# A change to a kernel

A Trainium2 kernel in raw Bass. Each change is traced through the code before it is run; then its result is given, and at the end why.

## The inputs

From the reference program:

~~~python
D_MODEL = 1024
BATCH = 1
SEQ = 256
DEPTH = 1
DEC_BATCH = 8
DEC_SEQ = 4
PAST_LEN = 256
PAGE_SIZE = 128
HEAD_DIM = 64
MIX_WIDTH = D_MODEL
SB_WIDTH = MIX_WIDTH // 2
NSA_WIDTH = MIX_WIDTH - SB_WIDTH
H_SB = SB_WIDTH // HEAD_DIM
H_NSA = NSA_WIDTH // HEAD_DIM
KV_GROUPS = 2
HPG = H_NSA // KV_GROUPS
COMP_BLOCK = 32
COMP_STRIDE = 16
COMP_HID = 128
SEL_BLOCK = 64
TOP_N = 8
WINDOW = 512
Q_BLOCK = 128
PEER_HEADS = 8
N_KEYS = 128
N_EXPERTS = N_KEYS * N_KEYS
PEER_TOPK = 16
D_KEY = 256
TOK_CHUNK = 256
ALPHA = (2.0 * DEPTH) ** 0.25
BETA = (8.0 * DEPTH) ** -0.25
LN_EPS = 1e-5
NEG = -1e30
FORCE = 1e4
SCALE = HEAD_DIM ** -0.5
OFF_SBKV = SB_WIDTH
OFF_QB = 3 * SB_WIDTH
OFF_NSAKV = OFF_QB + NSA_WIDTH
OFF_WIN = OFF_NSAKV + 4 * KV_GROUPS * HEAD_DIM
OFF_GATE = OFF_WIN + 2 * KV_GROUPS * HEAD_DIM
IN_COLS = OFF_GATE + 3 * H_NSA
kernel_name = 'hybrid_stickbreak_nsa_peer_step'
_drawn_inputs = setup_inputs
def setup_inputs(seed: int = 0) -> dict:
    key = jax.random.key(seed)
    ks = jax.random.split(key, 20)
    nrm = lambda k, shape, scale: jax.random.normal(k, shape, jnp.float32) * scale
    n_pages = PAST_LEN // PAGE_SIZE
    n_used = DEC_BATCH * n_pages
    n_pool = n_used + max(1, n_used // 4)
    win_buf = min(WINDOW, PAST_LEN)
    page_table = jax.random.permutation(ks[0], n_pool)[:n_used].reshape(DEC_BATCH, n_pages).astype(jnp.int32)
    return {
        'x_prompt': nrm(ks[1], (BATCH, SEQ, D_MODEL), 1.0),
        'x_sample': nrm(ks[2], (DEC_BATCH, DEC_SEQ, D_MODEL), 1.0),
        'cache_sb_kv': nrm(ks[3], (DEPTH, n_pool, PAGE_SIZE, 2, H_SB, HEAD_DIM), 1.0),
        'cache_nsa_kv': nrm(ks[4], (DEPTH, n_pool, PAGE_SIZE, 4, KV_GROUPS, HEAD_DIM), 1.0),
        'cache_win_kv': nrm(ks[5], (DEPTH, DEC_BATCH, win_buf, 2, KV_GROUPS, HEAD_DIM), 1.0),
        'page_table': page_table,
        'w_in': nrm(ks[6], (DEPTH, D_MODEL, IN_COLS), D_MODEL ** -0.5),
        'cmp_pe': nrm(ks[7], (DEPTH, 2, COMP_BLOCK, HEAD_DIM), 0.1),
        'cmp_w1': nrm(ks[8], (DEPTH, 2, COMP_BLOCK, HEAD_DIM, COMP_HID), (COMP_BLOCK * HEAD_DIM) ** -0.5),
        'cmp_w2': nrm(ks[9], (DEPTH, 2, COMP_HID, HEAD_DIM), COMP_HID ** -0.5),
        'mix_norm_g': 1.0 + nrm(ks[10], (DEPTH, MIX_WIDTH), 0.02),
        'w_out': nrm(ks[11], (DEPTH, MIX_WIDTH, D_MODEL), BETA * MIX_WIDTH ** -0.5),
        'ln1_g': 1.0 + nrm(ks[12], (DEPTH, D_MODEL), 0.02),
        'ln1_b': nrm(ks[13], (DEPTH, D_MODEL), 0.02),
        'peer_w_q': nrm(ks[14], (DEPTH, D_MODEL, PEER_HEADS * D_KEY), D_MODEL ** -0.5),
        'peer_sub_keys': nrm(ks[15], (DEPTH, PEER_HEADS, 2, N_KEYS, D_KEY // 2), (D_KEY // 2) ** -0.5),
        'peer_u': nrm(ks[16], (DEPTH, N_EXPERTS, D_MODEL), D_MODEL ** -0.5),
        'peer_v': nrm(ks[17], (DEPTH, N_EXPERTS, D_MODEL), BETA),
        'ln2_g': 1.0 + nrm(ks[18], (DEPTH, D_MODEL), 0.02),
        'ln2_b': nrm(ks[19], (DEPTH, D_MODEL), 0.02),
    }
def setup_inputs(seed=0):
    import zlib
    import numpy as np
    out = dict(_drawn_inputs(seed))
    spreads = {}
    factors = {}
    for name, (base, spread) in spreads.items():
        noise = np.random.default_rng([zlib.crc32(name.encode()), seed]).standard_normal(out[name].shape)
        drawn = base * np.exp(spread * noise) if base else spread * noise
        out[name] = __import__('jax').numpy.asarray(drawn.astype(out[name].dtype))
    for name, factor in factors.items():
        out[name] = (out[name] * factor).astype(out[name].dtype)
    return out
~~~

## The kernel

This version passes the check below. Parts that the changes do not touch are left out, as marked.

~~~python
from contextlib import ExitStack
import numpy as np
import concourse.bass as bass
from concourse import mybir
F32 = mybir.dt.float32
F32R = mybir.dt.float32r
BF16 = mybir.dt.bfloat16
I32 = mybir.dt.int32
U32 = mybir.dt.uint32
ALU = mybir.AluOpType
ACT = mybir.ActivationFunctionType
AX = mybir.AxisListType.X
D = 1024
KD = D // 128
# ... lines 15 to 17 left out
T = TP + NB * TS
TOK = [(0, 128), (128, 128), (256, 32)]
PAST = 256
# ... lines 21 to 29 left out
KA, VA, QB, CK, SK, SV, WK, WV, GT = 4, 8, 12, 16, 18, 19, 20, 21, 22
# ... lines 31 to 37 left out
def constants():
# ... lines 39 to 43 left out
    c["negones"] = -np.ones((128, 128))
    c["ones"] = np.ones((128, 128))
# ... lines 46 to 63 left out
    tab = np.zeros((128, 2, PAST + 32))
    slope = np.array(SLOPES)[rh][:, None]
    for w in range(2):
        b = w * 4 + R // 32
        tab[:, w, :PAST] = -slope * (PAST + rt[:, None] - np.arange(PAST)[None, :])
        nb, nt = np.arange(32) // 4, np.arange(32) % 4
        ok = (nb[None, :] == b[:, None]) & (nt[None, :] <= rt[:, None])
        tab[:, w, PAST:] = np.where(ok, -slope * (rt[:, None] - nt[None, :]), -BIG)
    c["stab"] = tab.reshape(128, -1)
    c["sctab"] = -slope * (PAST + rt[:, None] - cpos[None, :])
# ... lines 74 to 89 left out
    last = ["ident", "ones", "iota", "rowoff", "rowlen"]
# ... lines 91 to 97 left out
NLIVE = sum(CONST[n][1] for n in ("ident", "ones", "iota", "rowoff", "rowlen"))
def trunk(nc, xT, w_in, w_gate, w_out, w_q, keysT, uT, v, w1, pe_cmp, w2, vecs, cache_sb, cache_nsa,
# ... lines 100 to 102 left out
    with ctx:
# ... lines 104 to 118 left out
        vec = at("vec", [128, 5, KD], bump(5 * KD))
# ... lines 120 to 137 left out
        sqb = kvs[:, 0:KD, 512:512 + T]
# ... lines 139 to 143 left out
        o_hi = at("o_hi", [128, KD, T], o, F32R)
        o_lo = at("o_lo", [128, KD, T], o + KD * T, F32R)
# ... lines 146 to 148 left out
        spb = at("spb", [128, 2, 2, PAST + 32], o + VA * T)
        srow = at("srow", [128, T], o)
        rrow = at("rrow", [128, T], o + T)
        o += ZT * T
        oT = at("oT", [128, KD, T], o)
# ... lines 154 to 230 left out
        ps = ctx.enter_context(nc.psum_tensor("ps", [128, 8, 512], F32))
        def k(name, rows=128):
            a, n = CONST[name]
            return con[0:rows, a:a + n]
        def sem(name):
            return ctx.enter_context(nc.semaphore(name))
        con_in, small_in, pt_in, cmp_in, nsk_in, win_in, keys_in = map(
            sem, ("con_in", "small_in", "pt_in", "cmp_in", "nsk_in", "win_in", "keys_in"))
        x_in = [sem(f"x_in{q}") for q in range(4)]
        kv_in = [sem(f"kv_in{q}") for q in range(4)]
        x_h, x_l, o_h, o_l = map(sem, ("x_h", "x_l", "o_h", "o_l"))
        full = [sem(f"ring_full{r}") for r in range(4)]
        gate_mm, z_sb, v_mm, v_sb, gate_sb, q_ready, cmp_ready, zero_done = map(sem, (
            "gate_mm", "z_sb", "v_mm", "v_sb", "gate_sb", "q_ready", "cmp_ready", "zero_done"))
        pe_zero, ch_mm, ch_sb, ckv_mm, ckv_sb = map(sem, ("pe_zero", "ch_mm", "ch_sb", "ckv_mm", "ckv_sb"))
        sb_qk, sb_zc, sb_ln, sb_sp, sb_tri, sb_arg, sb_w, sb_pv, sb_o = map(sem, (
            "sb_qk", "sb_zc", "sb_ln", "sb_sp", "sb_tri", "sb_arg", "sb_w", "sb_pv", "sb_o"))
        ss_half, ss_qk, ss_ln, ss_sp, ss_tri, ss_arg, ss_w, ss_pv, ss_o = map(sem, (
            "ss_half", "ss_qk", "ss_ln", "ss_sp", "ss_tri", "ss_arg", "ss_w", "ss_pv", "ss_o"))
        nc_qk, nc_s, nc_e, nc_p, nc_t, nc_pt = map(sem, ("nc_qk", "nc_s", "nc_e", "nc_p", "nc_t", "nc_pt"))
        np_qk, np_s, np_e, np_p, np_t, np_pt, np_pv, np_o = map(sem, (
            "np_qk", "np_s", "np_e", "np_p", "np_t", "np_pt", "np_pv", "np_o"))
        ns_qk, ns_r, ns_t, ns_s, ns_e, ns_p, ns_tb, ns_pt, ns_pv, ns_o = map(sem, (
            "ns_qk", "ns_r", "ns_t", "ns_s", "ns_e", "ns_p", "ns_tb", "ns_pt", "ns_pv", "ns_o"))
        rm_sq, rm_mm, rm_sd, rm_on = map(sem, ("rm_sq", "rm_mm", "rm_sd", "rm_on"))
        m_pre = sem("m_pre")
        ln_mm, ln_c, ln_sq, ln_v, ln_sd, ln_g, ln_h = map(sem, (
            "ln_mm", "ln_c", "ln_sq", "ln_v", "ln_sd", "ln_g", "ln_h"))
        h_h, h_l, q_sb, s_mm, s_sb = map(sem, ("h_h", "h_l", "q_sb", "s_mm", "s_sb"))
        part_hi, w_mm = map(sem, ("part_hi", "w_mm"))
        part_lo = [sem(f"part_lo{r}") for r in range(4)]
        rt_exp_in, rt_exp, rt_pick, rt_t, rt_slot = map(sem, ("rt_exp_in", "rt_exp", "rt_pick", "rt_t", "rt_slot"))
        u_act, one_ready, g_mm, g_sb = map(sem, ("u_act", "one_ready", "g_mm", "g_sb"))
        spill = [sem(f"spill{r}") for r in range(2)]
        a_full = [sem(f"a_full{r}") for r in range(4)]
        y_mul, y_h, y_l, h_sum = map(sem, ("y_mul", "y_h", "y_l", "h_sum"))
        dve_link, act_link = map(sem, ("dve_link", "act_link"))
        out_y, out_kv, out_win = map(sem, ("out_y", "out_kv", "out_win"))
        N_IN, N_OUT, N_Q = GT, KD, 16
        AT_OUT, AT_Q = N_IN, N_IN + N_OUT
# ... lines 271 to 275 left out
        def place(n):
            return n % 4 if n < AT_U + U_ALONE else 4 + n % 2
        block = ctx.enter_context(nc.Block())
        @block.sync
        def _(sp):
            def load(n, src):
                if n >= 4:
                    sp.wait_ge(part_lo[n % 4], 2 * (n // 4))
                sp.dma_start(ring[:, n % 4, :], src).then_inc(full[n % 4], 16)
            load(0, w_in[0])
            for q in range(4):
# ... lines 287 to 293 stand in the diff
                load(AT_OUT + n, w_out[n])
            for n in range(N_Q):
                load(AT_Q + n, w_q[n])
            tile = lambda t, i, r: t[bass.ds(4 * i + r, 1)].rearrange("a p c -> (a p) c")
            def store(r, act_done, dst):
                sp.wait_ge(u_act, act_done)
                sp.dma_start(dst, u_out[:, r % 2, :]).then_inc(spill[r % 2], 16)
            for n in range(8):
                load(AT_U + n, uT[n])
# ... lines 303 to 327 left out
            for c in range(0, KD, 2):
                sp.wait_ge(ln_h, c + 2)
                sp.dma_start(y_out[:, c:c + 2, :], sqb[:, c:c + 2, :]).then_inc(out_y, 16)
# ... lines 331 to 334 left out
        def _(pool):
# ... lines 336 to 342 left out
            pool.dma_start(vec[:, :, :], vecs).then_inc(small_in, 16)
# ... lines 344 to 358 left out
            pool.dma_start(win_out[:, 0:PAST - TS, :], win_rows[:, TS:PAST, :]).then_inc(out_win, 16)
            pool.wait_ge(z_sb, 4 + ZT)
# ... lines 361 to 363 left out
            pool.dma_start(win_out[:, PAST - TS:PAST, 0:128], knat[:, :]).then_inc(out_win, 16)
            pool.dma_start(win_out[:, PAST - TS:PAST, 128:256], vnat[0:32, 2, 5, :]).then_inc(out_win, 16)
# ... lines 366 to 370 left out
        def _(pe):
            mm = nc.tensor.matmul
            ident = k("ident")
            pe.sem_inc(g_mm, 2)
# ... lines 375 to 380 left out
            def project(slot, x, bank, lows, between=lambda kd: None, kds=range(KD), x_low=None):
                for kd in kds:
                    if x_low is not None:
                        pe.wait_ge(x_low, kd + 1)
                    if kd % 4 == 0:
                        pe.wait_ge(lows[0], lows[1 + kd // 4])
                    ins = parts(slot, x[0][:, kd, :], x[1][:, kd, :], kd, bank, kd == 0, kd == KD - 1)
                    if kd % 4 == 3:
                        ins.then_inc(w_mm, 1)
                    between(kd)
            def halves(i, n):
                return part_lo[n % 4], 2 * i + (2 * (n // 4) + 1), 2 * i + (2 * (n // 4) + 2)
            x_parts, o_parts, h_parts = (x_hi, x_lo), (o_hi, o_lo), (h_hi, h_lo)
            with pe.Fori(0, 5) as i:
                for r in range(4):
                    pe.wait_ge(z_sb, 4 * i + r + 1)
                    project(r, x_parts, r, halves(i, r), x_low=None if r else x_l)
            for c in range(20, N_IN):
                pe.wait_ge(z_sb, c + 1)
                project(c % 4, x_parts, c % 4, halves(0, c))
            pe.wait_ge(small_in, 16 * 4)
            pe.wait_ge(z_sb, GT + 1)
# ... lines 403 to 406 left out
            pe.wait_ge(z_sb, 4 + ZT)
# ... lines 408 to 500 left out
            def ns_scores(br, keys_of):
                for b in range(NB):
                    rows = slice(b % 4 * 32, b % 4 * 32 + 32)
                    out = ps[rows, NS[br][b // 4], 0:PAST]
                    mm(out, qbd_b[:, b, :], keys_of(b), start=True, stop=True)
                for w in range(2):
                    ins = mm(ps[:, NS[br][w], PAST:PAST + 32], qbd_b[:, 4 * w:4 * w + 4, :],
# ... lines 508 to 527 left out
            ns_scores(1, lambda b: winkv[:, b, 0:PAST]).then_inc(ns_qk, 1)
# ... lines 529 to 536 left out
            def np_scores(n):
# ... lines 538 to 541 left out
                elif n == 0:
                    pe.wait_ge(ns_s, 1)
# ... lines 544 to 572 left out
                ins.then_inc(np_pv, 1)
            def ss_values(n):
                hp = n // 2
                if n % 2 == 0:
                    mm(ps[:, 7, hp * 64:(hp + 1) * 64], vnat[0:32, 2, hp, :], wb[0:32, 512 + hp * 64:576 + hp * 64],
                       start=True, stop=False)
                for b in range(n % 2 * 4, n % 2 * 4 + 4):
                    for p in range(2):
                        c = hp * 64 + b * 8
                        ins = mm(ps[:, 7, c:c + 8], kvs[:, 2 * b + p, 512 + hp * 128:640 + hp * 128],
# ... lines 583 to 598 stand in the diff
            pe.wait_ge(np_s, 8)
            for w in range(2):
                for br in range(2):
                    for p in range(2):
                        nc.tensor.transpose(ps[:, 2 + br, p * 256 + w * 128:p * 256 + (w + 1) * 128],
                                            spb[:, br, w, p * 128:(p + 1) * 128], ident)
                    nc.tensor.transpose(ps[0:32, 0, br * 256 + w * 128:br * 256 + (w + 1) * 128],
# ... lines 606 to 611 stand in the diff
                for br in range(2):
                    mm(ps[:, 4 + w, 0:128], ptns[:, br, w * 128:(w + 1) * 128], vnat[0:32, 2, 4 + br, :],
                       start=br == 0, stop=False)
                for b in range(4 * w, 4 * w + 4):
                    out = ps[b % 4 * 32:b % 4 * 32 + 32, 4 + w, 0:128]
                    for p in range(2):
                        c = slice(p * 256 + b * 32, p * 256 + (b + 1) * 32)
                        mm(out, ptss[:, 0, c], nsk[:, 2 * b + p, 128:256], start=False, stop=False)
# ... lines 620 to 639 stand in the diff
            def norm_sums(n, x):
                for c in range(KD):
                    pe.wait_ge(m_pre, KD * n + c + 1)
                    ins = mm(ps[:, 0, 0:T], k("ones"), x[:, c, :], start=c == 0, stop=c == KD - 1)
                ins.then_inc(ln_mm, 1)
                for c in range(KD):
                    pe.wait_ge(ln_sq, KD * n + c + 1)
                    ins = mm(ps[:, 1, 0:T], k("ones"), sqb[:, c, :], start=c == 0, stop=c == KD - 1)
                ins.then_inc(ln_v, 1)
            norm_sums(0, xTs)
# ... lines 650 to 656 left out
            for c in range(2):
                project((AT_Q + c) % 4, h_parts, c, halves(0, AT_Q + c), x_low=h_l)
            pe.wait_ge(keys_in, 16)
            with pe.Fori(0, 3) as i:
                for r in range(4):
                    scores(r, keys[:, bass.ds(4 * i + r, 1), :], 4 * i + (4 + r + 1), 4 * i + r + 1)
                    pe.wait_ge(q_sb, 4 * i + r + 3)
                    project((AT_Q + r + 2) % 4, h_parts, (r + 2) % 4, halves(i, AT_Q + r + 2))
            for c in (12, 13):
                scores(c % 4, keys[:, c, :], 4 + c + 1, c + 1)
                project((AT_Q + c + 2) % 4, h_parts, (c + 2) % 4, halves(0, AT_Q + c + 2))
            for r in range(4):
# ... lines 669 to 672 left out
                project((AT_U + r) % 4, h_parts, r, halves(0, AT_U + r))
            def experts_up(first, last):
                with pe.Fori(first, last) as i:
                    for r in range(4):
                        pe.wait_ge(u_act, 4 * i + r + 1)
                        project((AT_U + r) % 4, h_parts, r, halves(i, AT_U + r))
# ... lines 679 to 687 left out
            with pe.Fori(0, T // 32) as i:
                for r in range(4):
# ... lines 690 to 702 left out
                    project(4 + r % 2, h_parts, r, halves(i, AT_U + U_ALONE + r), pair)
# ... lines 704 to 713 left out
            for r in range(4):
                experts_down(r, halves(0, AT_V + r), r + 1, r == 0, False)
            with pe.Fori(1, NE // 4 - 1) as i:
                for r in range(4):
                    experts_down(r, halves(i, AT_V + r), 4 * i + r + 1, False, False)
            for r in range(4):
                experts_down(r, halves(0, AT_V + NE - 4 + r), NE - 3 + r, False, r == 3)
            norm_sums(1, yT)
        @block.scalar
        def _(act):
            A = nc.scalar.activation
            done = [0]
            def link(ins):
                done[0] += 1
                ins.then_inc(act_link, 1)
                act.wait_ge(act_link, done[0])
            def high(ring_slot, arrived, slot, half=None, used=None):
                act.wait_ge(full[ring_slot], arrived)
                if used is not None:
                    act.wait_ge(w_mm, used)
                x = slice(0, D) if half is None else slice(half * D // 2, (half + 1) * D // 2)
# ... lines 735 to 747 stand in the diff
                    nc.scalar.copy(zT[:, bass.ds(4 * i + r, 1), :], ps[:, r:r + 1, 0:T]).then_inc(z_sb, 1)
                    high(r, 16 * i + 32, r)
            for c in range(16, N_IN):
                act.wait_ge(w_mm, 2 * (c + 1))
                nc.scalar.copy(zT[:, c, :], ps[:, c % 4, 0:T]).then_inc(z_sb, 1)
                if c + 4 < N_IN:
                    high_of(c + 4)
            act.wait_ge(gate_mm, 1)
            nc.scalar.copy(zT[0:24, GT, :], ps[0:24, 2, 0:T]).then_inc(z_sb, 1)
            for tt, (t0, n) in enumerate(TOK):
                a, b = (4, 6, 0)[tt], (5, 7, 1)[tt]
                act.wait_ge(v_mm, tt + 1)
                nc.scalar.copy(vnat[0:n, tt, 0:4, :], ps[0:n, a, :].rearrange("p (a b) -> p a b", b=128))
                nc.scalar.copy(vnat[0:n, tt, 4:6, :], ps[0:n, b, 0:256].rearrange("p (a b) -> p a b", b=128))
                if tt == 2:
                    nc.scalar.copy(knat[:, :], ps[0:n, b, 256:384])
                A(gnat[0:n, tt, :], ps[0:n, b, 384:408], ACT.Exp, scale=-1.0).then_inc(v_sb, 1)
            def sb_soft(h):
# ... lines 766 to 769 left out
                nc.scalar.copy(zb[:, x], ps[:, 1 + h % 2, 0:384])
                ins = A(lb[:, x], ps[:, 1 + h % 2, 0:384], ACT.Abs)
                ins.then_inc(sb_zc, 1)
                act.wait_ge(sb_zc, h + 1)
                link(A(lb[:, x], lb[:, x], ACT.Exp, scale=-1.0))
                A(lb[:, x], lb[:, x], ACT.Ln, bias=1.0).then_inc(sb_ln, 1)
            def sb_exp(h):
# ... lines 777 to 780 left out
                A(wb[:, x], ab[:, x], ACT.Exp).then_inc(sb_w, 1)
            def hidden(j):
                act.wait_ge(ch_mm, j + 1)
                link(nc.scalar.copy(cb[:, j:j + 1], ps[:, 5 + j, 2 * NSEQ * NC_:2 * NSEQ * NC_ + 1]))
                A(hdn[:, j, :], ps[:, 5 + j, 0:2 * NSEQ * NC_], ACT.Gelu_apprx_tanh,
# ... lines 786 to 791 left out
            nc.scalar.copy(ckT[:, :, :], ps[:, 7, 0:NSEQ * NC_].rearrange("p (s n) -> p s n", n=NC_)).then_inc(ckv_sb, 1)
            act.wait_ge(ckv_mm, 2)
            for m in range(3):
                w = min(4, NSEQ - 4 * m)
                ins = nc.scalar.copy(cv[:, 4 * m:4 * m + w, :],
# ... lines 797 to 806 left out
            for rows, c, b in parts:
                w = c.stop - c.start
                nc.scalar.copy(zb[rows, c], ps[rows, b, 0:w])
                link(A(lb[rows, c], ps[rows, b, 0:w], ACT.Abs))
            for rows, c, b in parts:
                link(A(lb[rows, c], lb[rows, c], ACT.Exp, scale=-1.0))
            for rows, c, b in parts:
                ins = A(lb[rows, c], lb[rows, c], ACT.Ln, bias=1.0)
            ins.then_inc(ss_ln, 1)
            act.wait_ge(nc_s, 1)
            A(sc_[:, :, :], sc_[:, :, :], ACT.Exp).then_inc(nc_e, 1)
            act.wait_ge(ss_arg, 1)
            act.wait_ge(sb_pv, 8)
            for rows, c, b in parts:
                ins = A(wb[rows, c], ab[rows, c], ACT.Exp)
            ins.then_inc(ss_w, 1)
            act.wait_ge(nc_t, 1)
            for m in range(4):
                ins = nc.scalar.copy(ptc[:, 2 * m:2 * m + 2, :], ps[0:NC_, 3 + m, :].rearrange("p (h t) -> p h t", t=256))
            ins.then_inc(nc_pt, 1)
            def np_exp(n):
                act.wait_ge(np_s, n + 1)
                x = (n % 2) * 16
                for br in range(2):
                    for tt, c in enumerate((slice(0, 128), slice(128, 384))):
                        y = x + 2 * br + tt
                        ins = A(pb[:, n % 2, br, c], pb[:, n % 2, br, c], ACT.Exp, bias=sm[:, y:y + 1],
# ... lines 834 to 836 left out
            for n in range(8):
                if n + 1 < 8:
                    np_exp(n + 1)
                if n == 1:
                    act.wait_ge(ns_s, 1)
                    for w in range(2):
                        for br in range(2):
                            y = 64 + 2 * br + w
                            A(spb[:, br, w, :], spb[:, br, w, :], ACT.Exp, bias=sm[:, y:y + 1], accum_out=sm[:, y + 8:y + 9])
                        y = 64 + 4 + w
                        ins = A(ssc[:, w, :], ssc[:, w, :], ACT.Exp, bias=sm[:, y:y + 1], accum_out=sm[:, y + 8:y + 9])
                    ins.then_inc(ns_e, 1)
                act.wait_ge(np_t, n + 1)
# ... lines 850 to 875 stand in the diff
                act.wait_ge(rm_on, c + 1)
                nc.scalar.copy(o_hi[:, c, :], oT[:, c, :]).then_inc(o_h, 1)
            for n in range(AT_OUT, AT_Q):
                high_of(n + 4, 2 * AT_OUT + 4 + n - AT_OUT + 1 if n < AT_OUT + 4 else 2 * (n + 1))
            def norm_act(n, x, b, out, done):
                for c in range(KD):
                    act.wait_ge(ln_c, KD * n + c + 1)
                    A(sqb[:, c, :], x[:, c, :], ACT.Square).then_inc(ln_sq, 1)
                act.wait_ge(ln_sd, 2 * n + 1)
                A(srow[:, :], srow[:, :], ACT.Sqrt).then_inc(ln_sd, 1)
                for c in range(KD):
                    act.wait_ge(ln_g, KD * n + c + 1)
                    A(out[:, c, :], x[:, c, :], ACT.Identity, bias=vec[:, b, c:c + 1]).then_inc(done, 1)
# ... lines 889 to 891 left out
            act.sem_inc(q_sb, 4)
            act.sem_inc(s_sb, 4)
            def scores_out(c):
                act.wait_ge(s_mm, c + 1)
                nc.scalar.copy(sT[:, 0:2, c, :], ps[:, 4 + c % 4, 0:256].rearrange("p (t k) -> p t k", k=128))
                nc.scalar.copy(sT[0:32, 2, c, :], ps[0:32, 4 + c % 4, 256:384]).then_inc(s_sb, 1)
            for m in range(N_Q):
# ... lines 899 to 901 left out
                nc.scalar.copy(qT[:, m % 4, :], ps[:, m % 4, 0:T]).then_inc(q_sb, 1)
                high_of(AT_Q + m + 4)
                if m >= 2:
                    scores_out(m - 2)
            act.sem_inc(u_act, 4)
            act.sem_inc(g_sb, 4)
            def gelu(i, r, first=0):
# ... lines 909 to 911 left out
                A(u_out[:, r % 2, :], ps[:, r, 0:T], ACT.Gelu_apprx_tanh).then_inc(u_act, 1)
            def gelu_then_high(i, r, first=0):
# ... lines 914 to 916 left out
                high(slot, 16 * i + value, place(n))
# ... lines 918 to 925 left out
            for tt, (t0, n) in enumerate(TOK):
                A(pick[0:n, tt, 2, :], pick[0:n, tt, 2, :], ACT.Exp).then_inc(rt_exp, 1)
            for r in range(8):
                if r == 4:
                    for c in range(3):
                        act.wait_ge(rt_t, c + 1)
                        nc.scalar.copy(slotT[:, c, :], ps[:, 4 + c, 0:T]).then_inc(rt_slot, 1)
# ... lines 933 to 936 left out
            with act.Fori(0, T // 32) as i:
                for r in range(4):
                    slot, value = filled(AT_U + U_ALONE + r + 2)
                    for half in range(2):
# ... lines 941 to 944 left out
                        nc.scalar.copy(gates[:, :, bass.ds(32 * i + (8 * r + 4 * half), 4)],
                                       ps[:, 4 + (2 * r + half) % 4, :].rearrange("p (t j) -> p j t", j=128)
                                       ).then_inc(g_sb, 1)
            def high_y(r, ready, used=None):
# ... lines 949 to 951 left out
                nc.scalar.copy(y_hi[:, r % 2, :], a_in[:, r % 4, :]).then_inc(y_h, 1)
# ... lines 953 to 966 left out
            norm_act(1, yT, 4, sqb, ln_h)
        @block.vector
        def _(dve):
            V = nc.vector
            done = [0]
            def link(ins):
                done[0] += 1
                ins.then_inc(dve_link, 1)
                dve.wait_ge(dve_link, done[0])
            def low(highs, ring_slot, slot, half=None):
                dve.wait_ge(part_hi, highs)
                x = slice(0, D) if half is None else slice(half * D // 2, (half + 1) * D // 2)
                V.tensor_tensor(w_lo[slot][:, x], ring[:, ring_slot, x], w_hi[slot][:, x].bitcast(F32),
                                ALU.subtract).then_inc(part_lo[ring_slot], 2 if half is None else 1)
            lows, routed = [0], []
            def low_next():
                n = lows[0]
                if n == AT_U + U_ALONE - 4 and not routed:
                    return
                low(2 * (n + 1), n % 4, place(n))
                lows[0] = n + 1
            low_next()
            for c in range(KD):
                dve.wait_ge(x_h, c + 1)
                V.tensor_tensor(x_lo[:, c, :], xTs[:, c, :], x_hi[:, c, :].bitcast(F32), ALU.subtract).then_inc(x_l, 1)
            while lows[0] < N_IN:
                low_next()
            dve.wait_ge(z_sb, 4 + ZT)
            link(V.tensor_scalar(zT[:, 0:4, :], zT[:, 0:4, :], SCALE, None, ALU.mult))
            link(V.tensor_scalar(zT[:, QB:QB + 4, :], zT[:, QB:QB + 4, :], SCALE, None, ALU.mult))
# ... lines 997 to 1011 left out
            for rows, tt in ((slice(0, 128), slice(0, 2)), (slice(0, 32), slice(2, 3))):
                link(V.tensor_scalar(gnat[rows, tt, :], gnat[rows, tt, :], 1.0, None, ALU.add))
                link(V.reciprocal(gnat[rows, tt, :], gnat[rows, tt, :]))
            def sb_plus(h):
# ... lines 1016 to 1019 left out
                link(V.scalar_tensor_tensor(sp_[:, x:x + 384], zb[:, x:x + 384], 0.0, lb[:, x:x + 384],
                                            ALU.max, ALU.add))
                V.tensor_tensor(sp_[:, x:x + 128], sp_[:, x:x + 128], k("keep"), ALU.mult)
                V.tensor_tensor(sp_[:, x + 256:x + 384], sp_[:, x + 256:x + 384], k("keep"),
                                ALU.mult).then_inc(sb_sp, 1)
            def sb_out(hp):
                dve.wait_ge(sb_pv, 2 * hp + 2)
                V.tensor_copy(oT[:, hp, 0:256], ps[:, 5 + hp % 2, 0:256]).then_inc(sb_o, 1)
            sb_plus(0)
            for h in range(8):
# ... lines 1030 to 1035 left out
                V.tensor_tensor(ab[:, x:x + 384], zb[:, x:x + 384], ps[:, 3 + h % 2, 0:384],
                                ALU.add).then_inc(sb_arg, 1)
# ... lines 1038 to 1042 left out
            V.scalar_tensor_tensor(sp_[:, 0:512], zb[:, 0:512], 0.0, lb[:, 0:512], ALU.max, ALU.add)
            link(V.scalar_tensor_tensor(sp_[0:32, 512:768], zb[0:32, 512:768], 0.0, lb[0:32, 512:768],
                                        ALU.max, ALU.add))
            V.tensor_tensor(sp_[0:32, 512:768], sp_[0:32, 512:768], k("keepn", 32), ALU.mult).then_inc(ss_sp, 1)
            dve.wait_ge(nc_qk, 1)
            for g in range(2):
                ins = V.tensor_tensor(sc_[:, 8 * g:8 * g + 8, :],
                                      ps[:, 5 + g, 0:128].rearrange("p (a b) -> p a b", b=16)[:, :, 0:NC_],
                                      k("cbias").rearrange("p (a b) -> p a b", b=NC_)[:, 8 * g:8 * g + 8, :], ALU.add)
# ... lines 1052 to 1055 left out
            V.tensor_tensor(sc_[:, :, :], sc_[:, :, :], wide(mx), ALU.subtract).then_inc(nc_s, 1)
            dve.wait_ge(ss_tri, 1)
            dve.wait_ge(sb_w, 8)
            V.tensor_tensor(ab[:, 0:512], zb[:, 0:512], ps[:, 3, 0:512], ALU.add)
            V.tensor_tensor(ab[0:32, 512:768], zb[0:32, 512:768], ps[0:32, 4, 0:256], ALU.add).then_inc(ss_arg, 1)
# ... lines 1061 to 1063 left out
            link(V.tensor_tensor(v4, v4, cm, ALU.mult))
            link(V.tensor_reduce(tot, sc_[:, :, :], AX, ALU.add))
            link(V.tensor_scalar(tot, tot, 1.0, None, ALU.max))
            link(V.reciprocal(tot, tot))
            gate = gnat[:, 0:2, :].rearrange("p w (h b) -> p h w b", b=3)
            link(V.tensor_tensor(mx.rearrange("p (h w) -> p h w", w=2), tot.rearrange("p (h w) -> p h w", w=2),
                                 gate[:, :, :, 0], ALU.mult))
            V.tensor_tensor(sc_[:, :, :], sc_[:, :, :], wide(mx), ALU.mult).then_inc(nc_p, 1)
            dve.wait_ge(ns_qk, 1)
            dve.wait_ge(out_kv, 32)
            tab = k("stab").rearrange("p (w s) -> p w s", w=2)
            V.tensor_tensor(spb[:, 0, :, :], ps[:, 1:3, 0:PAST + 32], tab, ALU.add)
            for w in range(2):
                V.tensor_tensor(spb[:, 1, w, :], ps[:, (0, 7)[w], 0:PAST + 32], tab[:, w, :], ALU.add)
            V.tensor_tensor(ssc[:, :, :], ps[:, 1, 288:320].rearrange("p (w n) -> p w n", n=16)[:, :, 0:NC_],
                            k("sctab").unsqueeze(1).to_broadcast([128, 2, NC_]), ALU.add)
            g3 = gtmp[:, :, :].rearrange("p w (h b) -> p w h b", b=3)
            link(V.tensor_tensor(g3, ps[:, 1, 320:368].rearrange("p (w h b) -> p w h b", h=8, b=3),
                                 k("rowhead").unsqueeze(1).unsqueeze(3).to_broadcast([128, 2, 8, 3]), ALU.mult))
            V.tensor_reduce(sm[:, 64:68].rearrange("p (b w) -> p b w", w=2), spb[:, :, :, :], AX, ALU.max, negate=True)
            V.tensor_reduce(grow[:, :, :], gtmp[:, :, :].rearrange("p w (h b) -> p w b h", b=3), AX, ALU.add)
            link(V.tensor_reduce(sm[:, 68:70], ssc[:, :, :], AX, ALU.max, negate=True))
            V.tensor_copy(sm[:, 88:90], sm[:, 68:70]).then_inc(ns_s, 1)
            HEADS = [(n // 2, n % 2) for n in range(8)]
            def np_bias(n):
                r, g = HEADS[n]
                dve.wait_ge(np_qk, n + 1)
# ... lines 1091 to 1096 left out
                link(V.scalar_tensor_tensor(pb[:, n % 2, :, :], k("dist").unsqueeze(1).to_broadcast([128, 2, 384]),
                                            SLOPES[g * 4 + r], ps[:, b:b + 2, 0:384], ALU.mult, ALU.add))
# ... lines 1099 to 1101 left out
            def np_scale(n):
# ... lines 1103 to 1106 left out
                link(V.reciprocal(sm[:, x + 4:x + 8], sm[:, x + 4:x + 8]))
                link(V.tensor_tensor(sm[:, x + 8:x + 12].rearrange("p (b w) -> p b w", w=2),
                                     sm[:, x + 4:x + 8].rearrange("p (b w) -> p b w", w=2),
                                     gnat[:, 0:2, 3 * h + 1:3 * h + 3].rearrange("p w b -> p b w"), ALU.mult))
                for br in range(2):
                    for tt, c in enumerate((slice(0, 128), slice(128, 384))):
                        y = x + 8 + 2 * br + tt
                        ins = V.tensor_scalar(pb[:, n % 2, br, c], pb[:, n % 2, br, c], sm[:, y:y + 1], None, ALU.mult)
                ins.then_inc(np_p, 1)
            def np_out(r):
                dve.wait_ge(np_pv, 2 * r + 2)
                V.tensor_copy(oT[:, 4 + r, 0:256], ps[:, 6, 0:256]).then_inc(np_o, 1)
            def ns_scale():
                dve.wait_ge(ns_e, 1)
                link(V.reciprocal(sm[:, 72:78], sm[:, 72:78]))
                V.tensor_tensor(sm[:, 80:84].rearrange("p (b w) -> p b w", w=2),
                                sm[:, 72:76].rearrange("p (b w) -> p b w", w=2),
                                grow[:, :, 1:3].rearrange("p w b -> p b w"), ALU.mult)
                link(V.tensor_tensor(sm[:, 84:86], sm[:, 76:78], grow[:, :, 0], ALU.mult))
                for w in range(2):
                    for br in range(2):
                        y = 80 + 2 * br + w
                        V.tensor_scalar(spb[:, br, w, :], spb[:, br, w, :], sm[:, y:y + 1], None, ALU.mult)
                    ins = V.tensor_scalar(ssc[:, w, :], ssc[:, w, :], sm[:, 84 + w:85 + w], None, ALU.mult)
                ins.then_inc(ns_p, 1)
# ... lines 1132 to 1134 left out
                    np_bias(n + 1)
                np_scale(n)
                if n == 1:
                    ns_scale()
                if n in (3, 5, 7):
                    np_out((n - 3) // 2)
            np_out(3)
            dve.wait_ge(ss_pv, 1)
            for g in range(2):
                half = slice(g * HD, (g + 1) * HD)
# ... lines 1145 to 1181 stand in the diff
                for c in range(KD):
                    V.tensor_tensor(x[:, c, :], x[:, c, :], srow[:, :], ALU.subtract).then_inc(ln_c, 1)
                dve.wait_ge(ln_v, n + 1)
                V.tensor_scalar(srow[:, :], ps[:, 1, 0:T], 1.0 / D, EPS, ALU.mult, ALU.add).then_inc(ln_sd, 1)
                dve.wait_ge(ln_sd, 2 * n + 2)
                link(V.reciprocal(rrow[:, :], srow[:, :]))
                for c in range(KD):
                    V.scalar_tensor_tensor(x[:, c, :], x[:, c, :], vec[:, g, c:c + 1], rrow[:, :],
                                           ALU.mult, ALU.mult).then_inc(ln_g, 1)
                    after(c)
            for c in range(KD):
                dve.wait_ge(w_mm, 2 * AT_OUT + (4 + c + 1 if c < 4 else 2 * (c + 1)))
                V.scalar_tensor_tensor(xTs[:, c, :], xTs[:, c, :], ALPHA, ps[:, 4 + c % 4, 0:T],
                                       ALU.mult, ALU.add).then_inc(m_pre, 1)
                if c < KD - 1:
                    low_next()
            def h_low(c):
                dve.wait_ge(h_h, c + 1)
                V.scalar_tensor_tensor(h_lo[:, c, :], xTs[:, c, :], vec[:, 2, c:c + 1], h_hi[:, c, :].bitcast(F32),
                                       ALU.add, ALU.subtract).then_inc(h_l, 1)
# ... lines 1202 to 1204 left out
            while lows[0] < AT_Q + 4:
                low_next()
            owed = [1.0]
            def pace(work, per_tile=PACE):
                owed[0] += work / per_tile
                while owed[0] >= 1:
                    low_next()
# ... lines 1212 to 1236 left out
            for tt, (t0, n) in enumerate(TOK):
# ... lines 1238 to 1240 left out
                for i in range(5):
                    w = ROWLEN[i]
                    V.tensor_tensor(cand[R, :, ROWOFF[i]:ROWOFF[i] + w], s2[:, :, 0:w],
                                    s1[:, :, i:i + 1].to_broadcast([n, 8, w]), ALU.add)
                V.tensor_tensor(cand[R, :, ROWOFF[5]:ROWOFF[8]].rearrange("p h (i j) -> p h i j", j=2),
                                s1[:, :, 5:8].unsqueeze(3).to_broadcast([n, 8, 3, 2]),
                                s2[:, :, 0:2].unsqueeze(2).to_broadcast([n, 8, 3, 2]), ALU.add)
                link(V.tensor_tensor(cand[R, :, ROWOFF[8]:NCAND], s1[:, :, 8:16],
                                     s2[:, :, 0:1].to_broadcast([n, 8, 8]), ALU.add))
# ... lines 1250 to 1252 left out
                V.tensor_tensor(pick[R, tt, 2, :].rearrange("p (h k) -> p h k", k=TOPK), topv[R, :, :],
                                topv[R, :, 0:1].to_broadcast([n, 8, TOPK]), ALU.subtract).then_inc(rt_exp_in, 1)
                link(V.tensor_copy(posf[R, :], pos[R, :, :].rearrange("p h k -> p (h k)")))
                V.tensor_copy(dlt[R, :, :, 0:1], idf[R, :, :, 0:1])
                link(V.tensor_tensor(dlt[R, :, :, 1:TOPK], idf[R, :, :, 1:TOPK], idf[R, :, :, 0:TOPK - 1], ALU.subtract))
# ... lines 1258 to 1261 left out
                def pick_from(out, steps):
                    link(V.tensor_tensor(prod[R, :, :].rearrange("p (h k) i -> p h k i", k=TOPK),
                                         step[R, :, :].rearrange("p (h k) i -> p h k i", k=TOPK), steps, ALU.mult))
                    pace(1)
                    link(V.tensor_reduce(out, prod[R, :, :], AX, ALU.add))
# ... lines 1267 to 1270 left out
                link(V.tensor_tensor(posf[R, :], posf[R, :], rowo[R, :], ALU.subtract))
# ... lines 1272 to 1275 left out
            while lows[0] < AT_U + U_ALONE - 4:
                low_next()
            routed.append(True)
            for tt, (t0, n) in enumerate(TOK):
# ... lines 1280 to 1282 left out
                link(V.tensor_reduce(ssum[R, tt, :], e, AX, ALU.add))
                link(V.reciprocal(ssum[R, tt, :], ssum[R, tt, :]))
                V.tensor_tensor(e, e, ssum[R, tt, :].unsqueeze(2).to_broadcast([n, 8, TOPK]), ALU.mult).then_inc(rt_pick, 1)
            while lows[0] < AT_U + U_ALONE:
                low_next()
# ... lines 1288 to 1294 left out
            with dve.Fori(0, T // 32) as i:
                for r in range(4):
                    for q in range(4):
                        t0 = 8 * r + 2 * q
                        dve.wait_ge(g_mm, 16 * i + (4 * r + q + 1))
                        for t in range(2):
                            at_t = bass.ds(32 * i + (t0 + t), 1)
                            V.tensor_scalar(one_a[:, q % 2, t, :], k("iota"), slotT[:, 0, at_t], slotT[:, 2, at_t],
                                            ALU.is_equal, ALU.mult)
# ... lines 1304 to 1310 left out
            def weigh(r, j, arrived):
                dve.wait_ge(a_full[r], arrived)
                V.tensor_tensor(a_in[:, r, :].unsqueeze(1), a_in[:, r, :].unsqueeze(1), gates[:, j, :],
                                ALU.mult).then_inc(y_mul, 1)
            def low_y(r, ready):
                dve.wait_ge(y_h, ready)
                V.tensor_tensor(y_lo[:, r % 2, :], a_in[:, r % 4, :], y_hi[:, r % 2, :].bitcast(F32),
                                ALU.subtract).then_inc(y_l, 1)
# ... lines 1319 to 1336 left out
            for r in range(4):
                lows_down(0, NE - 4 + r, r < 3)
                c = slice(2 * r, 2 * r + 2)
                V.tensor_tensor(yT[:, c, :], h_hi[:, c, :].bitcast(F32), h_lo[:, c, :].bitcast(F32), ALU.add
                                ).then_inc(h_sum, 1)
            dve.wait_ge(h_sum, 4)
            for c in range(KD):
                dve.wait_ge(w_mm, 2 * (AT_V + NE) - 1 + c // 4)
                V.scalar_tensor_tensor(yT[:, c, :], yT[:, c, :], ALPHA, ps[:, c, 0:T],
                                       ALU.mult, ALU.add).then_inc(m_pre, 1)
            norm(1, yT, 3)
def lay_out(x_prompt, x_sample, cache_sb_kv, cache_nsa_kv, cache_win_kv, page_table, w_in, cmp_pe, cmp_w1,
# ... lines 1349 to 1353 left out
    def tiles(w):
# ... lines 1355 to 1372 left out
    win = np_(cache_win_kv)[0].reshape(NB, PAST, 2, 128)
    win_kT = win[:, :, 0].transpose(2, 0, 1)
    win_v = win[:, :, 1].reshape(NB, 2, 128, 128).transpose(2, 0, 1, 3).reshape(128, NB, 256)
    return {
        "xT": f(feat(x)), "w_in": f(tiles(w[:, :GT * 128])),
        "w_gate": f(w[:, GT * 128:].reshape(KD, 128, 24).transpose(1, 0, 2)),
        "w_out": f(tiles(wo)), "w_q": f(tiles(np_(peer_w_q)[0])),
# ... lines 1380 to 1387 left out
        "win_rows": f(win.reshape(NB, PAST, 256)), "page_table": f(np_(page_table).reshape(1, PAGES)),
        "consts": CONST_ARRAY,
    }
OUTPUTS = [((128, KD, T), "float32"), ((128, 14, T), "float32"), ((NB, PAST, 256), "float32")]
def take_out(y, kv, win):
# ... lines 1393 to 1396 left out
    return (c(y[:TP].reshape(1, TP, D)), c(y[TP:].reshape(NB, TS, D)),
# ... lines 1398 to 1400 left out
            c(win.reshape(1, NB, PAST, 2, 2, HD)))
# ... lines 1402 to 1413 left out
~~~

## The check

Each version is built for the chip and then run in the instruction-level simulator with its race detector on. The run must end, and the outputs must be finite and agree with the reference within bounds. A version can fail by a data race, a semaphore race, a deadlock, NaN or inf, wrong values, a read of memory that it has not written, or a refusal by the build. The simulator fills memory that was never written with NaN and refuses most reads of bytes that still belong to an earlier tile.

## Change 1, to the kernel above

~~~diff
--- before.py
+++ after.py
@@ -287,7 +287,7 @@
                 sp.dma_start(xTs[:, 2 * q:2 * q + 2, :], xT[:, 2 * q:2 * q + 2, :]).then_inc(x_in[q], 16)
             for n in range(1, N_IN):
                 load(n, w_in[n])
-                if n == 8:
+                if n == 6:
                     sp.dma_start(con[:, :], consts).then_inc(con_in, 16)
             sp.wait_ge(ss_w, 1)
             for n in range(N_OUT):
@@ -583,16 +583,18 @@
                                  wb[:, p * 256 + c:p * 256 + c + 8], start=False, stop=(b == NB - 1 and p == 1))
                 if n == 7:
                     ins.then_inc(ss_pv, 1)
+            pe.wait_ge(ss_w, 1)
+            ss_values(0)
             np_scores(0)
             np_scores(1)
-            pe.wait_ge(ss_w, 1)
+            ss_values(1)
             for n in range(9):
                 if n < 8:
                     np_turn(n)
                 if n + 2 < 8:
                     np_scores(n + 2)
-                if n < 8:
-                    ss_values(n)
+                if n + 2 < 8:
+                    ss_values(n + 2)
                 if n >= 1:
                     np_values(n - 1)
             pe.wait_ge(ns_p, 1)
@@ -606,6 +608,12 @@
                                         spb[:, br, w, 256:288], ident)
                 ins = nc.tensor.transpose(ps[0:NC_, 1, w * 128:(w + 1) * 128], ssc[:, w, :], ident)
             ins.then_inc(ns_tb, 1)
+            def rms_sums(m):
+                for j in range(4):
+                    pe.wait_ge(rm_sq, 4 * m + j + 1)
+                    ins = mm(ps[:, (7, 3)[m], 0:T], k("ones"), sqb[:, 4 * m + j, :], start=j == 0, stop=j == 3)
+                ins.then_inc(rm_mm, 1)
+            rms_sums(0)
             pe.wait_ge(ns_pt, 1)
             pe.wait_ge(np_pt, 8)
             for w in range(2):
@@ -620,20 +628,18 @@
                         mm(out, ptss[:, 1, c], winkv[:, b, 256 + p * 128:384 + p * 128], start=False, stop=False)
                     ins = mm(out, ptcs[:, b * 32:(b + 1) * 32], cv[:, 1 + b, :], start=False, stop=True)
             ins.then_inc(ns_pv, 1)
-            def rms_sums(m):
-                for j in range(4):
-                    pe.wait_ge(rm_sq, 4 * m + j + 1)
-                    ins = mm(ps[:, (7, 3)[m], 0:T], k("ones"), sqb[:, 4 * m + j, :], start=j == 0, stop=j == 3)
-                ins.then_inc(rm_mm, 1)
-            rms_sums(0)
             pe.wait_ge(ns_r, 1)
             for w in range(2):
                 ins = nc.tensor.transpose(ps[:, 6, w * 128:(w + 1) * 128], os_[:, w, :], ident)
             ins.then_inc(ns_t, 1)
+            def first_tiles(tiles, kds):
+                for c in tiles:
+                    project(place(AT_OUT + c), o_parts, 4 + c, halves(0, AT_OUT + c), kds=kds, x_low=o_l)
+            first_tiles((0, 1), range(4))
             rms_sums(1)
-            for kds in (range(4), range(4, KD)):
-                for c in range(4):
-                    project(place(AT_OUT + c), o_parts, 4 + c, halves(0, AT_OUT + c), kds=kds, x_low=o_l)
+            pe.wait_ge(ns_o, 1)
+            first_tiles((2, 3), range(4))
+            first_tiles(range(4), range(4, KD))
             for c in range(4, KD):
                 pe.wait_ge(m_pre, c - 3)
                 project(place(AT_OUT + c), o_parts, c, halves(0, AT_OUT + c))
@@ -735,13 +741,13 @@
                 nc.scalar.copy(w_hi[slot][:, x], ring[:, ring_slot, x]).then_inc(part_hi, 2 if half is None else 1)
             def high_of(n, used=None):
                 high(*filled(n), place(n), used=used)
+            act.sem_inc(z_sb, 4)
             high_of(0)
             for c in range(KD):
                 act.wait_ge(x_in[c // 2], 16)
                 nc.scalar.copy(x_hi[:, c, :], xTs[:, c, :]).then_inc(x_h, 1)
             for n in range(1, 4):
                 high_of(n)
-            act.sem_inc(z_sb, 4)
             with act.Fori(0, 4) as i:
                 for r in range(4):
                     act.wait_ge(w_mm, 8 * i + 2 * (r + 1))
@@ -850,26 +856,28 @@
                 if n >= 2:
                     act.wait_ge(np_pv, n - 1)
                 nc.scalar.copy(ptb[:, n % 2, :, :], ps[:, 4:6, 0:384]).then_inc(np_pt, 1)
+            act.wait_ge(ss_o, 1)
+            for c in range(4):
+                A(sqb[:, c, :], oT[:, c, :], ACT.Square).then_inc(rm_sq, 1)
             act.wait_ge(ns_tb, 1)
             nc.scalar.copy(ptss[:, :, :], ps[:, 2:4, :])
             nc.scalar.copy(ptns[:, :, :], ps[0:32, 0, :].rearrange("p (a b) -> p a b", b=256))
             nc.scalar.copy(ptcs[:, :], ps[0:NC_, 1, 0:256]).then_inc(ns_pt, 1)
-            act.wait_ge(ss_o, 1)
+            act.wait_ge(rm_sd, 1)
+            A(srow[:, :], srow[:, :], ACT.Sqrt).then_inc(rm_sd, 1)
+            for n in range(AT_OUT, AT_OUT + 2):
+                high_of(n)
             for c in range(4):
-                A(sqb[:, c, :], oT[:, c, :], ACT.Square).then_inc(rm_sq, 1)
-            for n in range(AT_OUT, AT_OUT + 4):
+                act.wait_ge(rm_on, c + 1)
+                nc.scalar.copy(o_hi[:, c, :], oT[:, c, :]).then_inc(o_h, 1)
+            for n in range(AT_OUT + 2, AT_OUT + 4):
                 high_of(n)
             act.wait_ge(ns_pv, 1)
             nc.scalar.copy(os_[:, :, :], ps[:, 4:6, 0:128]).then_inc(ns_r, 1)
-            act.wait_ge(rm_sd, 1)
-            A(srow[:, :], srow[:, :], ACT.Sqrt).then_inc(rm_sd, 1)
             act.wait_ge(ns_o, 1)
             act.wait_ge(np_o, 4)
             for c in range(4, KD):
                 A(sqb[:, c, :], oT[:, c, :], ACT.Square).then_inc(rm_sq, 1)
-            for c in range(4):
-                act.wait_ge(rm_on, c + 1)
-                nc.scalar.copy(o_hi[:, c, :], oT[:, c, :]).then_inc(o_h, 1)
             act.wait_ge(rm_sd, 3)
             A(rrow[:, :], rrow[:, :], ACT.Sqrt).then_inc(rm_sd, 1)
             for c in range(4, KD):
@@ -1145,37 +1153,41 @@
                 ins = V.tensor_copy(oT[half, 0:4, TP:T].rearrange("p h (b t) -> p h b t", t=TS),
                                     ps[half, 7, 0:256].rearrange("p (h b g t) -> p h b g t", h=4, b=NB, g=2)[:, :, :, g, :])
             ins.then_inc(ss_o, 1)
-            for q in range(4):
-                low_next()
+            def scaled(c):
+                V.scalar_tensor_tensor(oT[:, c, :], oT[:, c, :], vec[:, 0, c:c + 1], (srow, rrow)[c // 4][:, :],
+                                       ALU.mult, ALU.mult).then_inc(rm_on, 1)
+            def o_low(c):
+                dve.wait_ge(o_h, c + 1)
+                V.tensor_tensor(o_lo[:, c, :], oT[:, c, :], o_hi[:, c, :].bitcast(F32), ALU.subtract).then_inc(o_l, 1)
             dve.wait_ge(small_in, 16 * 4)
             dve.wait_ge(rm_mm, 1)
             V.tensor_scalar(srow[:, :], ps[:, 7, 0:T], 1.0 / 512, EPS, ALU.mult, ALU.add).then_inc(rm_sd, 1)
+            dve.wait_ge(rm_sd, 2)
+            link(V.reciprocal(srow[:, :], srow[:, :]))
+            for c in range(4):
+                scaled(c)
+            low_next()
+            low_next()
+            for c in range(4):
+                o_low(c)
+            low_next()
+            low_next()
             dve.wait_ge(ns_t, 1)
             for g in range(2):
                 half = slice(g * HD, (g + 1) * HD)
                 ins = V.tensor_copy(oT[half, 4:8, TP:T].rearrange("p r (b t) -> p b r t", t=TS),
                                     ps[half, 6, 0:256].rearrange("p (b g r t) -> p b g r t", g=2, r=4, t=TS)[:, :, g, :, :])
             ins.then_inc(ns_o, 1)
-            def scaled(c):
-                V.scalar_tensor_tensor(oT[:, c, :], oT[:, c, :], vec[:, 0, c:c + 1], (srow, rrow)[c // 4][:, :],
-                                       ALU.mult, ALU.mult).then_inc(rm_on, 1)
-            def o_low(c):
-                dve.wait_ge(o_h, c + 1)
-                V.tensor_tensor(o_lo[:, c, :], oT[:, c, :], o_hi[:, c, :].bitcast(F32), ALU.subtract).then_inc(o_l, 1)
-            dve.wait_ge(rm_sd, 2)
-            link(V.reciprocal(srow[:, :], srow[:, :]))
-            for c in range(4):
-                scaled(c)
             dve.wait_ge(rm_mm, 2)
             V.tensor_scalar(rrow[:, :], ps[:, 3, 0:T], 1.0 / 512, EPS, ALU.mult, ALU.add).then_inc(rm_sd, 1)
-            for c in range(3):
-                o_low(c)
             dve.wait_ge(rm_sd, 4)
             link(V.reciprocal(rrow[:, :], rrow[:, :]))
             for c in range(4, KD):
                 scaled(c)
-            for c in range(3, KD):
-                o_low(c)
+                if c >= 6:
+                    o_low(c - 2)
+            o_low(6)
+            o_low(7)
             def norm(n, x, g, after=lambda c: None):
                 dve.wait_ge(ln_mm, n + 1)
                 link(V.tensor_scalar(srow[:, :], ps[:, 0, 0:T], 1.0 / D, None, ALU.mult))
~~~

### Trace

**Step 1. The hunks in order.**
- SP: the `con` load goes out after `load(6)` instead of `load(8)`; semaphore `con_in`.
- PE: `pe.wait_ge(ss_w, 1)` and `ss_values(0)` now precede `np_scores(0)`; `ss_values(1)` follows `np_scores(1)`; the loop calls `ss_values(n + 2)`. PSUM bank 7; `ss_pv`.
- PE: `rms_sums(0)` moves between the `ns_tb` increment and the `ns_pt` wait; bank 7, `sqb[0:4]`, `rm_sq`, `rm_mm`.
- PE: the output projection splits into `first_tiles((0, 1), range(4))`, `rms_sums(1)`, a new wait on `ns_o`, tiles 2 and 3, then the second halves; banks 4 to 7 and 3.
- ACT: `act.sem_inc(z_sb, 4)` goes first.
- ACT: squares 0 to 3, the `srow` Sqrt, and the `o_hi` copies 0 to 3 move earlier; `high_of` is split two and two.
- DVE: `srow` reciprocal, `scaled(0..3)` and `o_low(0..3)` move before the `ns_t` copies; the four `low_next` calls are split; the last `o_low` calls interleave with `scaled`.

**Step 2. `con` load.** Does the earlier issue block a load? `load(n)` waits on `part_lo[n % 4]` at `2 * (n // 4)`; the DMA itself waits on nothing, and nothing it needs is produced later. Consumers wait on `con_in`, whose count is unchanged. No cycle arises.

**Step 3. `ss_values(0)` and bank 7.** For n = 0, hp = 0, and `mm(ps[:, 7, hp * 64:(hp + 1) * 64], ..., start=True, stop=False)` writes bank 7, columns 0 to 63, all partitions. Who used bank 7 last? On PE, `ns_scores(1, ...)` writes `ps[rows, NS[br][b // 4], 0:PAST]` and `ps[:, NS[br][w], PAST:PAST + 32]`. The `NS` table is left out, but the DVE reader shows it: `V.tensor_tensor(spb[:, 1, w, :], ps[:, (0, 7)[w], 0:PAST + 32], tab[:, w, :], ALU.add)`. For w = 1 it reads bank 7, columns 0 to 287. The columns overlap at 0 to 63.

What orders that read before the new write? DVE announces the reads as finished with `.then_inc(ns_s, 1)` on the `sm[:, 88:90]` copy. The printed PE wait on it is inside `np_scores`: `elif n == 0: pe.wait_ge(ns_s, 1)`. In the old order `np_scores(0)` ran first, so every `ss_values` call stood behind that wait. Now `ss_values(0)` stands in front of it, behind only `pe.wait_ge(ss_w, 1)`.

**Step 4. Does `ss_w` imply `ns_s`?** ACT raises `ss_w` after `nc_s`, `ss_arg` and `sb_pv`. DVE order is: `nc_s`, `ss_arg`, the `nc_p` work, `dve.wait_ge(ns_qk, 1)`, `dve.wait_ge(out_kv, 32)`, then the bank 1, 2, 0 and 7 reads, then `ns_s`. So `ss_arg` comes well before the bank 7 read, and `ss_w` can reach 1 while DVE is still on `nc_p` or is held on `out_kv` for DMA completions. It gives no order.

**Step 5. Could an unseen line close it?** Lines 529 to 536 lie between `ns_scores(1)` and `np_scores`, and are left out. A wait there on `nc_p` or `nc_pt` would not help: DVE's `nc_p` precedes the bank 7 read, and ACT's `nc_pt` needs only `nc_t`. A wait on `ns_s` or something after it (`ns_e`, `ns_p`) would. The surviving `ns_s` wait in `np_scores(0)` would be redundant if one stood there, so the printed lines point to none, though the lines themselves cannot be checked. PE's own order does not help either, since the reader is another engine. The Trainium skill's PSUM page says that a TensorE write and a VectorE read of one bank and quadrant at once is a collision that the hardware does not arbitrate, and that the engines must be ordered by semaphore per bank and quadrant. The finding: bank 7 is written by PE with nothing shown ordering it after DVE's read. If the matmul lands first, the window scores for w = 1 also come out wrong.

**Step 6. The rest of the `ss_values` sequence.** Calls run 0, 1, then n + 2 for n = 0 to 5, that is 2 to 7. Even calls open a column range and the next odd call closes it, so hp 0 ends before hp 1 starts and clears bits. `ss_pv` is raised at 7 during n = 5. All eight calls occur once.

**Step 7. `rms_sums(0)`.** It waits on `rm_sq` 1 to 4. ACT's squares follow `act.wait_ge(ss_o, 1)`; DVE raises `ss_o` after `np_out(3)` and `ss_pv`, both met by PE work already issued (`np_values(7)` at n = 8). PE raises `ns_tb` first, and ACT reaches it later. No cycle. `sqb` overlays `kvs` columns from 512, which `ss_values` read; `ss_pv` then `ss_o` order that. Bank 7 is reused for sums only after DVE's `ss_o` copies read it. This one is clean.

**Step 8. `srow` chain.** `rm_sd` goes 1 (DVE), 2 (ACT Sqrt), 3 (DVE `rrow`), 4 (ACT); waits are 1, 2, 3, 4 in the same order. ACT now waits on `rm_sd` 1 before `ns_pv`; DVE gives it after `rm_mm` 1, which PE gives before it needs `ns_pt`, and `ns_pt` precedes the Sqrt on ACT. It proceeds.

**Step 9. Early `o_hi` and `o_lo`.** They are written after `rm_mm` 1, no longer after `ns_pv`. What shares their bytes is placed on left-out lines, so whether `ptss`, `nsk` or `os_` overlap them stays open.

**Step 10. Projection.** Tiles 0 and 1 write banks 4 and 5 after `ns_r`, which follows ACT's `os_` copy of those banks. Tiles 2 and 3 write banks 6 and 7 after `ns_o`; DVE's reads of bank 6 and of the bank 7 sums precede that increment. `rms_sums(1)` writes bank 3 after `ns_pt`, and its `rm_sq` 5 to 8 come from ACT after `ns_o`. The `w_mm` count still gains four first halves before any second half, matching `2 * AT_OUT + 4 + c + 1`.

**Step 11. Low parts.** `high_of(22)` and `high_of(23)` precede the `o_hi` copies; DVE does `scaled(0..3)`, two `low_next`, `o_low(0..3)`, two more. ACT's copies need only `rm_on`, already raised. The tail `o_low` order is 4, 5, 6, 7, with `o_l` counting to 8. No hang.

**Step 12. `z_sb`.** Raising it by 4 earlier lets PE pass that wait, but `project` still waits on `x_l` and `part_lo`; banks 0 to 3 are untouched by others. It holds.

**Step 13. Weighing.** The fault ranked first is bank 7: `ss_values(0)` against DVE's read for `spb[:, 1, 1, :]`, unordered on the printed lines. Wrong scores would follow from the same overlap, but the race is met first. Second is the unseen overlay of `o_hi`. The forecast is a data race reported in PSUM.

Verdict before the run: it fails with a data race (chance of passing: 15 in 100).

### Result

The version failed with a data race.

~~~text
PsumBankConflict: PSUM bank conflict (core 0): PE WRITE(ps) and the earlier DVE READ(ps) both use PSUM bank 7, partitions 0-31, and nothing orders them: the earlier instruction is DVE instruction #102 and engine PE is only synchronized with DVE instructions through #99.
Prior Instruction I-4748 : DVE TensorTensor out=[dt.float32@spb_63_set+864:[[1152, 128], [1, 288]]] in=[dt.float32@ps_set+3584:[[4096, 128], [1, 288]], dt.float32@con_49_set+1870:[[2949, 128], [1, 288]]] op=AluOpType.add 
Current Instruction I-1695 :  PE Matmult wait:S[ss_w]>=1 out=[dt.float32@ps_set+3584:[[4096, 128], [1, 64]]] in=[dt.float32@wb_84_set+512:[[768, 32], [1, 64]], dt.float32@vnat_54_set+1536:[[2304, 32], [1, 128]]] start_tensor_calc=True stop_tensor_calc=False tile_size=(32, 128) tile_position=(0, 0) 
~~~

## Trying a fix

Step 3 found it: offset 3584 is 7 * 512, bank 7; `spb` offset 864 is 3 * 288, so br 1, w 1. DVE #102 reads that window table; PE knows only #99. `ss_values(0)` needs its own wait on `ns_s` beside `ss_w`, which keeps the new order.

~~~diff
--- before.py
+++ after.py
@@ -585,4 +585,5 @@
                     ins.then_inc(ss_pv, 1)
             pe.wait_ge(ss_w, 1)
+            pe.wait_ge(ns_s, 1)
             ss_values(0)
             np_scores(0)
~~~

DVE raises `ns_s` behind the bank 7 read, so the first `ss_values` matmul now follows it. The wait adds no cycle: `np_scores(0)` already waits for the same count, and DVE reaches it without any `ss_values` result. No count changes. The remaining risk is the change's earlier `o_hi` and `o_lo` writes, now before `ns_pv`: they could meet bytes still read, on left-out placement lines. Chance of passing: 82 in 100.

The patched version passed the check.

The run confirms that PE's first `ss_values` matmul is now ordered behind DVE's bank 7 read and that no second fault shows; the patched version was not run on a chip. The patch cures the race with more order than needed: `ns_s` comes only after DVE's later `ssc`, `g3` and `sm` work, so overlap of `ss_values(0)` with that work is given up. The forecast's risk for `o_hi` and `o_lo`, which rested on left-out lines, did not appear.

## Why change 1 failed

In the passing kernel `np_scores(0)` preceded every `ss_values` call, so its `ns_s` wait covered DVE's bank 7 read as well. The deciding rule is on the Trainium skill's PSUM page: a TensorE write and a VectorE read of one bank and quadrant need a semaphore between them, since the hardware does not arbitrate. On a chip the results could be wrong when the timings meet; this was not run.

The trace in hindsight. Steps 3 and 4 decided it, and they hold: the bank 7 overlap, then `ss_w` reachable before DVE's read. Step 5 rested on left-out lines; the message settles that no wait there closed the race.

Step 9 left open what `o_hi` shares, and step 13 ranked that second. The patched version keeps those early writes, and the simulator raised no complaint.

To carry over. When a matmul group is moved earlier on PE, list the last read or write of its PSUM bank and quadrants by each other engine and check that a wait standing before the new place covers it; a wait left behind inside a later call no longer does.
